# A change to a kernel

A Trainium2 kernel in Tile. Each change is traced through the code before it is run; then its result is given, and at the end why.

## The inputs

From the reference program:

~~~python
D_MODEL = 2048
BATCH = 1
SEQ = 256
DEPTH = 1
DEC_BATCH = 1
DEC_SEQ = 64
PAST_LEN = 512
CHUNK = 64
ATTN_WIDTH = 1024
SGU_WIDTH = 1024
HEAD_DIM = 64
N_HEADS = ATTN_WIDTH // HEAD_DIM
N_KV_HEADS = 2
GQA_GROUP = N_HEADS // N_KV_HEADS
WINDOW = 128
N_BAND = WINDOW // CHUNK
N_BUCKETS = 32
MAX_DISTANCE = 128
SGU_CHUNK = 128
SGU_GROUPS = 8
SGU_GROUP_CH = SGU_WIDTH // SGU_GROUPS
D_FF = 4 * D_MODEL
KV_WIDTH = N_KV_HEADS * HEAD_DIM
IN_WIDTH = ATTN_WIDTH + 2 * KV_WIDTH + 2 * SGU_WIDTH
EPS = 1e-6
NEG_INF = -1e30
kernel_name = 'hymba_swa_sink_gmlp_stream_step'
_drawn_inputs = setup_inputs
def setup_inputs(seed: int = 0) -> dict:
    key = jax.random.key(seed)
    ks = jax.random.split(key, 20)
    f32 = jnp.float32
    cache_len = min(WINDOW, PAST_LEN)
    def nrm(k, shape, scale):
        return jax.random.normal(k, shape, f32) * scale
    def gain(k, shape):
        return 1.0 + 0.05 * jax.random.normal(k, shape, f32)
    return {
        'x_prompt': nrm(ks[0], (BATCH, SEQ, D_MODEL), 1.0),
        'x_sample': nrm(ks[1], (DEC_BATCH, DEC_SEQ, D_MODEL), 1.0),
        'cache_attn_k': nrm(ks[2], (DEPTH, DEC_BATCH, cache_len, N_KV_HEADS, HEAD_DIM), 1.0),
        'cache_attn_v': nrm(ks[3], (DEPTH, DEC_BATCH, cache_len, N_KV_HEADS, HEAD_DIM), 1.0),
        'rel_bias_table': nrm(ks[4], (N_BUCKETS, N_HEADS), 0.5),
        'ln_mix_g': gain(ks[5], (DEPTH, D_MODEL)),
        'w_in': nrm(ks[6], (DEPTH, D_MODEL, IN_WIDTH), D_MODEL ** -0.5),
        'q_norm_g': gain(ks[7], (DEPTH, HEAD_DIM)),
        'k_norm_g': gain(ks[8], (DEPTH, HEAD_DIM)),
        'attn_sinks': nrm(ks[9], (DEPTH, N_KV_HEADS, GQA_GROUP), 0.5),
        'sgu_norm_g': gain(ks[10], (DEPTH, SGU_WIDTH)),
        'sgu_w': nrm(ks[11], (DEPTH, SGU_GROUPS, SGU_CHUNK, SGU_CHUNK), SGU_CHUNK ** -0.5),
        'sgu_b': 1.0 + 0.1 * jax.random.normal(ks[12], (DEPTH, SGU_GROUPS, SGU_CHUNK), f32),
        'out_norm_attn_g': gain(ks[13], (DEPTH, ATTN_WIDTH)),
        'out_norm_sgu_g': gain(ks[14], (DEPTH, SGU_WIDTH)),
        'w_out': nrm(ks[15], (DEPTH, ATTN_WIDTH + SGU_WIDTH, D_MODEL), (ATTN_WIDTH + SGU_WIDTH) ** -0.5),
        'ln_ffn_g': gain(ks[16], (DEPTH, D_MODEL)),
        'w_ffn_up': nrm(ks[17], (DEPTH, D_MODEL, D_FF), D_MODEL ** -0.5),
        'w_ffn_down': nrm(ks[18], (DEPTH, D_FF, D_MODEL), D_FF ** -0.5),
    }
def setup_inputs(seed=0):
    import zlib
    import numpy as np
    out = dict(_drawn_inputs(seed))
    spreads = {}
    factors = {'attn_sinks': 8.0}
    for name, (base, spread) in spreads.items():
        noise = np.random.default_rng([zlib.crc32(name.encode()), seed]).standard_normal(out[name].shape)
        drawn = base * np.exp(spread * noise) if base else spread * noise
        out[name] = __import__('jax').numpy.asarray(drawn.astype(out[name].dtype))
    for name, factor in factors.items():
        out[name] = (out[name] * factor).astype(out[name].dtype)
    return out
~~~

## The kernel

This version passes the check below.

~~~python
from contextlib import ExitStack, nullcontext
import concourse.bass as bass
import concourse.tile as tile
from concourse import mybir
from concourse._compat import with_exitstack
from concourse.masks import make_identity
F32 = mybir.dt.float32
F32R = mybir.dt.float32r
I32 = mybir.dt.int32
AF = mybir.ActivationFunctionType
ALU = mybir.AluOpType
AX = mybir.AxisListType
P = 128
T = 320
TP = 384
TT = [(0, 128), (128, 128), (256, 64)]
DM = 2048
KT = DM // P
DFF = 8192
FB = 16
EPS = 1e-6
GELU_A = 0.044715
GELU_S = 0.7978845608028654
HD = 64
@with_exitstack
def hymba_step_kernel(ctx: ExitStack, tc: tile.TileContext, i, o):
    nc = tc.nc
    const = ctx.enter_context(tc.tile_pool(name="const", bufs=1))
    actp = ctx.enter_context(tc.tile_pool(name="actp", bufs=2))
    wp = ctx.enter_context(tc.tile_pool(name="wp", bufs=3))
    sm = ctx.enter_context(tc.tile_pool(name="sm", bufs=2))
    phase1 = ExitStack()
    at = phase1.enter_context(tc.tile_pool(name="at", bufs=2))
    dram = ctx.enter_context(tc.tile_pool(name="dram", bufs=1, space=bass.MemoryType.DRAM))
    ps_acc = ctx.enter_context(tc.tile_pool(name="ps_acc", bufs=2, space=bass.MemoryType.PSUM))
    ps_sc = ctx.enter_context(tc.tile_pool(name="ps_sc", bufs=1, space=bass.MemoryType.PSUM))
    ps_m = ctx.enter_context(tc.tile_pool(name="ps_m", bufs=2, space=bass.MemoryType.PSUM))
    def misc():
        return ps_m.tile([P, 512], F32, name="misc", tag="misc")
    def score_bank(p, name="s_ps"):
        return ps_sc.tile([P, 512], F32, name=f"{name}{p}", tag=f"s{p}")
    def big(name):
        return actp.tile([P, KT, T], F32R, name=name, tag="A", bufs=2)
    def blk(name, shape, dt=F32):
        return actp.tile(shape, dt, name=name, tag="B", bufs=6)
    xv = i["xT"].rearrange("(kt p) t -> p kt t", p=P)
    xT = const.tile([P, KT, T], F32, name="xT")
    cols = const.tile([P, 58], F32, name="cols")
    g_mix, g_ffn = cols[:, 0:16], cols[:, 16:32]
    g_oa, g_os = cols[:, 32:40], cols[:, 40:48]
    g_q, g_k = cols[:, 48:49], cols[:, 49:50]
    g_sv = cols[:, 50:58]
    tab = const.tile([32, 16], F32, name="tab")
    oneh = sm.tile([32, 255], F32, name="oneh", tag="w1", bufs=3)
    nc.scalar.dma_start(out=cols, in_=i["cols"])
    idle = sm.tile([P, 256], F32, name="idle", tag="w1", bufs=3)
    nc.vector.memset(idle, 0.0)
    ident = const.tile([P, P], F32, name="ident")
    make_identity(nc, ident)
    nhalf = const.tile([P, 16], F32, name="nhalf")
    nc.vector.memset(nhalf, -0.5)
    warm = const.tile([P, 1], F32, name="warm")
    nc.scalar.activation(out=warm, in_=nhalf[:, 0:1], func=AF.Exp)
    warm_ps = misc()
    for _ in range(3):
        nc.tensor.matmul(out=warm_ps[:, 0:256], lhsT=idle[:, 0:128], rhs=idle[:, 0:256], start=True, stop=True)
    inv_1k = const.tile([P, 1], F32, name="inv_1k")
    nc.vector.memset(inv_1k, 1.0 / 1024)
    mean_dm = const.tile([P, P], F32R, name="mean_dm")
    nc.gpsimd.memset(mean_dm.bitcast(F32), 1.0 / DM)
    mean_1k = const.tile([P, P], F32R, name="mean_1k")
    nc.gpsimd.memset(mean_1k.bitcast(F32), 1.0 / 1024)
    mean_hd = const.tile([P, P], F32R, name="mean_hd")
    nc.gpsimd.memset(mean_hd.bitcast(F32), 0.0)
    for h in range(2):
        nc.gpsimd.memset(mean_hd[h * HD:(h + 1) * HD, h * HD:(h + 1) * HD].bitcast(F32), 1.0 / HD)
    hone = const.tile([P, 2], F32, name="hone")
    nc.vector.memset(hone, 0.0)
    nc.vector.memset(hone[0:HD, 0:1], 1.0)
    nc.vector.memset(hone[HD:P, 1:2], 1.0)
    loads, between, rests, steps, narrow, carry = [], [], [], [], [], []
    def load(out, in_):
        for o_, i_ in [(out, in_)] + [between.pop(0) for _ in range(min(4, len(between)))]:
            with tc.issue_after(loads[-1].ins) if loads else nullcontext():
                loads.append(nc.sync.dma_start(out=o_, in_=i_))
    def halves(raw, hi, lo, pinned=False):
        pin = tc.keep_in_program_order if pinned else lambda ins: ins
        return (pin(nc.scalar.activation(out=hi, in_=raw, func=AF.Copy)).ins,
                pin(nc.vector.tensor_tensor(out=lo, in0=raw, in1=hi.bitcast(F32), op=ALU.subtract)).ins)
    def w_tiles():
        return (wp.tile([P, 4, 256], F32R, name="w_hi", tag="w_hi", bufs=3),
                wp.tile([P, 4, 256], F32R, name="w_lo", tag="w_lo", bufs=3))
    def products(w, k0, nk, c0, ps, rh, rl, deep=None, between_pieces={}, halves_behind={}):
        wv = w.rearrange("(kt p) n -> p kt n", p=P)
        behind = carry.pop() if carry else None
        steps.clear()
        for a in range(0, nk, 4):
            raw = (deep or wp).tile([P, 4, 256], F32, name="w_raw", tag="w_raw")
            hi, lo = w_tiles()
            load(raw, wv[:, k0 + a:k0 + a + 4, c0:c0 + 256])
            with tc.issue_after(halves_behind[a // 4]()) if a // 4 in halves_behind else nullcontext():
                high, low = halves(raw, hi, lo)
            tail = isinstance(ps, list) and a + 4 == nk
            for k, g in [(k, g) for g in range(2) for k in range(4)] if tail else [(k, g) for k in range(4) for g in range(2)]:
                kk = a + k
                for x, (w_, r_) in enumerate(((hi, rh), (hi, rl), (lo, rh))):
                    out = ps[g][:, 0:T] if isinstance(ps, list) else ps[:, g, 0:T]
                    with tc.issue_after(behind) if behind else nullcontext():
                        mm = nc.tensor.matmul(out=out, lhsT=w_[:, k, g * P:(g + 1) * P], rhs=r_(kk),
                                              start=(kk == 0 and x == 0), stop=(kk == nk - 1 and x == 2))
            steps.append((high, low, mm.ins))
            if a // 4 in between_pieces:
                with tc.issue_after(mm.ins):
                    between_pieces[a // 4]()
                    behind = narrow[-1]
                if a + 4 == nk:
                    carry.append(behind)
    def sums(name):
        return sm.tile([P, T], F32, name=name, tag="ssq", bufs=2)
    def acc_tile():
        return ps_acc.tile([P, 2, 512], F32, name="acc", tag="acc")
    def product(w, k0, nk, c0, rh, rl, deep=None, apart=False, **kw):
        ps = [misc(), misc()] if apart else acc_tile()
        products(w, k0, nk, c0, ps, rh, rl, deep=deep, **kw)
        return ps
    def rstd_rows(sq, weight, eps):
        st = misc()
        for t in range(3):
            mm = nc.tensor.matmul(out=st[:, t:t + 1], lhsT=sq[:, t * P:(t + 1) * P], rhs=weight, start=True, stop=True)
        narrow.append(mm.ins)
        r = sm.tile([P, 3], F32, name="r_rows", tag="r_rows")
        nc.vector.tensor_scalar(out=r, in0=st[:, 0:3], scalar1=eps, scalar2=None, op0=ALU.add)
        rs = sm.tile([P, 3], F32, name="rs_rows", tag="rs_rows")
        nc.gpsimd.tensor_tensor(out=rs, in0=r, in1=nhalf[:, 0:3], op=ALU.pow)
        return rs
    def rstd(acc, mean, eps, out):
        hl = sm.tile([P, 2, T], F32R, name="n_hl", tag="w2", bufs=4)
        hi, lo = hl[:, 0], hl[:, 1]
        nc.scalar.activation(out=hi, in_=acc, func=AF.Copy)
        rests.append(nc.vector.tensor_tensor(out=lo, in0=acc, in1=hi.bitcast(F32), op=ALU.subtract).ins)
        ps = misc()
        nc.tensor.matmul(out=ps[:, 0:T], lhsT=mean, rhs=hi, start=True, stop=False)
        narrow.append(nc.tensor.matmul(out=ps[:, 0:T], lhsT=mean, rhs=lo, start=False, stop=True).ins)
        xt = sm.tile([P, 2, T], F32, name="n_xt", tag="w2", bufs=4)
        x, t = xt[:, 0], xt[:, 1]
        nc.vector.tensor_scalar(out=x, in0=ps[:, 0:T], scalar1=eps, scalar2=3e38, op0=ALU.add, op1=ALU.min)
        nc.vector.tensor_scalar(out=out.bitcast(I32), in0=x.bitcast(I32), scalar1=-0.5, scalar2=float(0x5F3759DF),
                                op0=ALU.mult, op1=ALU.add)
        for _ in range(3):
            nc.vector.tensor_tensor(out=t, in0=out, in1=out, op=ALU.mult)
            nc.vector.scalar_tensor_tensor(out=t, in0=t, scalar=-0.5, in1=x, op0=ALU.mult, op1=ALU.mult)
            nc.vector.scalar_tensor_tensor(out=out, in0=t, scalar=1.5, in1=out, op0=ALU.add, op1=ALU.mult)
        return out
    def spread(rs, out):
        bc = misc()
        for t, (t0, n) in enumerate(TT):
            mm = nc.tensor.matmul(out=bc[:, t0:t0 + n], lhsT=rs[:, t:t + 1].to_broadcast([P, P]),
                                  rhs=ident[:, 0:n], start=True, stop=True)
        narrow.append(mm.ins)
        nc.vector.tensor_copy(out=out, in_=bc[:, 0:T])
        return out
    def rstd_b(name):
        return sm.tile([P, T], F32, name=name, tag="rstd_b", bufs=2)
    def split(src, g, hi, lo, pinned=False):
        pin = tc.keep_in_program_order if pinned else lambda ins: ins
        pin(nc.scalar.activation(out=hi, in_=src, func=AF.Copy, scale=g))
        pin(nc.vector.scalar_tensor_tensor(out=lo, in0=src, scalar=g, in1=hi.bitcast(F32), op0=ALU.mult,
                                           op1=ALU.subtract))
    XH, XL = big("XH"), big("XL")
    xh, xl = (lambda k: XH[:, k]), (lambda k: XL[:, k])
    w_in = i["w_in"]
    qT = blk("qT", [P, 5, 8, 64])
    ao = blk("ao", [P, 8, T])
    kv_ps = acc_tile()
    q0_ps = [score_bank(g, "q0_ps") for g in range(2)]
    wv = w_in.rearrange("(kt p) n -> p kt n", p=P)
    for a, n in [(a, 1) for a in range(8)] + [(a, 2) for a in range(8, KT, 2)]:
        if a % 4 == 0:
            ahead = blk("w_first", [P, 2, 4, 256])
        raw = ahead[:, :, a % 4:a % 4 + n]
        load(xT[:, a:a + n], xv[:, a:a + n])
        for k in range(n if a else 0):
            load(raw[:, :, k], wv[:, a + k, 0:2048].rearrange("p (j c) -> p j c", j=2)[:, :, 0:256])
        for k in range(a, a + n):
            split(xT[:, k], g_mix[:, k:k + 1], XH[:, k], XL[:, k], pinned=True)
        hi, lo = [t.rearrange("p (j k) c -> p j k c", j=2)[:, :, 0:n] for t in w_tiles()]
        if a:
            high, low = halves(raw, hi, lo, pinned=True)
        else:
            for j in range(2):
                load(raw[:, j, 0], wv[:, 0, j * 1024:j * 1024 + 256])
                high, low = halves(raw[:, j, 0], hi[:, j, 0], lo[:, j, 0], pinned=True)
        for x, (w_, r_) in enumerate(((hi, xh), (hi, xl), (lo, xh))):
            for j, k, g in [(j, k, g) for j in range(2) for k in range(n) for g in range(2)]:
                ps = q0_ps[g] if j == 0 else kv_ps[:, g]
                mm = nc.tensor.matmul(out=ps[:, 0:T], lhsT=w_[:, j, k, g * P:(g + 1) * P], rhs=r_(a + k),
                                      start=(a + k == 0 and x == 0), stop=(a + k == KT - 1 and x == 2))
        steps.append((high, low, mm.ins))
        if a == 2:
            between.extend(((oneh, i["onehot"]), (tab, i["table"])))
        if a == 5:
            b_ps = misc()
            with tc.issue_after(mm.ins):
                nc.tensor.matmul(out=b_ps[0:16, 0:255], lhsT=tab, rhs=oneh, start=True, stop=True)
        if a == 7:
            b_row = sm.tile([16, 255], F32, name="b_row", tag="w1", bufs=3)
            with tc.issue_after(low):
                nc.vector.tensor_copy(out=b_row, in_=b_ps[0:16, 0:255])
            b_dram = dram.tile([16, 15, 255], F32, name="b_dram")
            nc.gpsimd.dma_start(out=b_dram, in_=b_row[:, None, :].to_broadcast([16, 15, 255]))
    kvx = blk("kvx", [P, 768])
    kn = kvx[:, 0:448]
    vT = kvx[:, 448:768]
    nc.sync.dma_start(out=kn[:, 256:384], in_=i["ckT"])
    kzv = blk("kzv", [P, 2176])
    kz = kzv[:, 0:896].rearrange("p (h k) -> p h k", h=2)
    vz = kzv[:, 896:1664].rearrange("p (x h d) -> p x h d", x=6, h=2)
    cv = i["cv"].rearrange("k (h d) -> k h d", h=2)
    vC = vz[:, 5]
    between.append((vC[0:96], cv[0:96]))
    sinks = at.tile([P, 8], F32, name="sinks", bufs=1)
    nc.sync.dma_start(out=sinks, in_=i["sinks"])
    sgb = at.tile([P, 8, P], F32, name="sgb", bufs=1)
    wsT = at.tile([P, 8, P], F32, name="wsT", bufs=1)
    bias = at.tile([P, 2, 4, 192], F32, name="bias", bufs=1)
    HS = 15 * 255
    for hh in range(2):
        for p in range(2):
            for j in range(4):
                src = bass.AP(tensor=b_dram.tensor, offset=b_dram.offset + (4 * j + 2 * hh + p) * HS + 63,
                              ap=[[247, 8], [254, 8], [1, 192]])
                between.append((bias[hh * HD:(hh + 1) * HD, p, j], src))
    between.append((sgb.rearrange("p g i -> p (g i)"), i["sgu_b"].to_broadcast([P, 1024])))
    between.append((wsT, i["sgu_wT"]))
    ssq2 = sm.tile([P, 2, T], F32, name="ssq2", tag="w2", bufs=4)
    for k in range(0, KT, 2):
        sq = sm.tile([P, 2, T], F32, name="sq2", tag="w2", bufs=4) if k else ssq2
        with tc.issue_after(steps[min(8 + k // 2, 11)][0]):
            nc.scalar.activation(out=sq, in_=xT[:, k:k + 2], func=AF.Square)
        if k:
            nc.vector.tensor_tensor(out=ssq2, in0=ssq2, in1=sq, op=ALU.add)
    ssq = sums("ssq")
    nc.vector.tensor_tensor(out=ssq, in0=ssq2[:, 0], in1=ssq2[:, 1], op=ALU.add)
    kv = sm.tile([P, 2, T], F32, name="kv", tag="w2", bufs=4)
    with tc.issue_after(steps[-1][0]):
        nc.scalar.activation(out=kv, in_=kv_ps[:, :, 0:T], func=AF.Copy)
    rk, rx = rstd_b("rk"), rstd_b("rx")
    rq = at.tile([P, 4, 10], F32, name="rq", bufs=1)
    def evict_q(g, q_ps):
        qg = qT[:, :, 2 * g:2 * g + 2]
        rx_b = rx.rearrange("p (b t) -> p b t", b=5)
        if g == 0:
            for a in range(2):
                nc.vector.tensor_tensor(out=qg[:, :, a], in0=q_ps[a][:, 0:T].rearrange("p (b t) -> p b t", b=5),
                                        in1=rx_b, op=ALU.mult)
        else:
            nc.vector.tensor_tensor(out=qg.rearrange("p b a t -> p a b t"),
                                    in0=q_ps[:, :, 0:T].rearrange("p a (b t) -> p a b t", b=5),
                                    in1=rx_b[:, None].to_broadcast([P, 2, 5, 64]), op=ALU.mult)
        sq = sm.tile([P, 5, 2, 64], F32, name="qsq", tag="w2", bufs=4)
        nc.scalar.activation(out=sq, in_=qg, func=AF.Square)
        return sq
    def norm_q(g, sq):
        st = misc()
        for b in range(5):
            mm = nc.tensor.matmul(out=st[:, 2 * b:2 * b + 2], lhsT=sq[:, b].rearrange("p a t -> p (a t)"), rhs=hone,
                                  start=True, stop=True)
        narrow.append(mm.ins)
        r = at.tile([P, 10], F32, name="r_q", tag="r_q")
        nc.vector.tensor_scalar(out=r, in0=st[:, 0:10], scalar1=HD * EPS, scalar2=None, op0=ALU.add)
        nc.gpsimd.tensor_tensor(out=rq[:, g], in0=r, in1=nhalf[:, 0:10], op=ALU.pow)
    vn = {t0: vz[:, x] for x, t0 in enumerate((0, 96, 64, 160, 224))}
    def values(*xs):
        for x in xs:
            t0, n = ((0, 128), (96, 96), (64, 96), (160, 96), (224, 96))[x]
            vps = misc()
            narrow.append(nc.tensor.transpose(out=vps[0:n, 0:P], in_=vT[:, t0:t0 + n], identity=ident).ins)
            nc.vector.tensor_copy(out=vn[t0][0:n], in_=vps[0:n, 0:P].rearrange("k (h d) -> k h d", h=2))
    q1_ps = product(w_in, 0, KT, 256, xh, xl, between_pieces={0: lambda: rstd(ssq, mean_dm, EPS, rx)},
                    halves_behind={2: lambda: rests[-1]})
    zk = kv[:, 0]
    nc.vector.tensor_tensor(out=zk, in0=zk, in1=rx, op=ALU.mult)
    nc.vector.tensor_tensor(out=vT, in0=kv[:, 1], in1=rx, op=ALU.mult)
    ksq = sums("ksq")
    nc.scalar.activation(out=ksq, in_=zk, func=AF.Square)
    q0_sq = evict_q(0, q0_ps)
    q1_sq = []
    def first_norms():
        rstd(ksq, mean_hd, EPS, rk)
        norm_q(0, q0_sq)
        q1_sq.append(evict_q(1, q1_ps))
    def keys():
        for dst, c in ((kn[:, 0:256], slice(0, 256)), (kn[:, 384:448], slice(256, 320))):
            nc.vector.scalar_tensor_tensor(out=dst, in0=zk[:, c], scalar=g_k, in1=rk[:, c], op0=ALU.mult, op1=ALU.mult)
        for h in range(2):
            hs = slice(h * HD, (h + 1) * HD)
            nc.vector.tensor_scalar(out=kz[hs, h], in0=kn[hs], scalar1=g_q[hs], scalar2=None, op0=ALU.mult)
        nc.gpsimd.dma_start(out=kz[HD:P, 0], in_=kz[0:HD, 0])
        nc.gpsimd.dma_start(out=kz[0:HD, 1], in_=kz[HD:P, 1])
        nc.gpsimd.dma_start(out=o["kpT"], in_=kn[:, 128:256])
        nc.gpsimd.dma_start(out=o["ksT"], in_=kn[:, 384:448])
        nc.gpsimd.dma_start(out=o["vpT"], in_=vT[:, 128:256])
        nc.gpsimd.dma_start(out=o["vsT"], in_=vT[:, 256:320])
        values(0, 1)
    q2_ps = product(w_in, 0, KT, 512, xh, xl,
                    between_pieces={0: first_norms, 1: lambda: norm_q(1, q1_sq[0]), 2: keys,
                                    3: lambda: values(2, 3)})
    q2_sq = evict_q(2, q2_ps)
    blocks = [
        (0, 0, 64, 128, [(vn[0], 128)]),
        (64, 0, 128, 64, [(vn[0], 128)]),
        (128, 0, 192, 0, [(vn[0], 96), (vn[96], 96)]),
        (192, 64, 192, 0, [(vn[64], 96), (vn[160], 96)]),
        (256, 256, 192, 0, [(vC, 96), (vn[224], 96)]),
    ]
    sinks_pj = sinks.rearrange("x (p j) -> x p j", p=2)
    units = [(b, kv) for kv in range(2) for b in range(5)]
    probs, turned = {}, {}
    room = blk("vnat", [P, 2560])
    vnat = room[:, 0:2048].rearrange("p (t c) -> p t c", t=2)
    pts = [kzv[:, 1664:2176], room[:, 2048:2560]]
    def scores(u):
        blk_, kv = units[u]
        q0, k0, nk, b0, parts = blocks[blk_]
        js = slice(2 * kv, 2 * kv + 2)
        s_ps = [score_bank(p) for p in range(2)]
        for j in range(2):
            a = 2 * (2 * kv + j)
            for p in range(2):
                hs = slice(p * HD, (p + 1) * HD)
                mm = nc.tensor.matmul(out=s_ps[p][:, j * nk:(j + 1) * nk],
                                      lhsT=qT[hs, blk_, a:a + 2].rearrange("p a t -> p (a t)"),
                                      rhs=kz[hs, kv, k0:k0 + nk], start=True, stop=True)
        narrow.append(mm.ins)
        s = at.tile([P, 2, 2, 192], F32, name="s", tag="s", bufs=3)
        if nk < P:
            nc.gpsimd.memset(s[:, :, :, nk:P], 0.0)
        for p in range(2):
            for j in range(2):
                c = 2 * blk_ + p
                nc.vector.scalar_tensor_tensor(out=s[:, p, j, 0:nk], in0=s_ps[p][:, j * nk:(j + 1) * nk],
                                               scalar=rq[:, 2 * kv + j, c:c + 1],
                                               in1=bias[:, p, 2 * kv + j, b0:b0 + nk], op0=ALU.mult, op1=ALU.add)
        m = at.tile([P, 2, 2], F32, name="m", tag="m")
        nc.vector.tensor_reduce(out=m, in_=s[:, :, :, 0:nk], axis=AX.X, op=ALU.max)
        sk = sinks_pj[:, :, js]
        nc.vector.tensor_tensor(out=m, in0=m, in1=sk, op=ALU.max)
        nm = at.tile([P, 2, 2], F32, name="nm", tag="nm")
        nc.vector.tensor_scalar(out=nm, in0=m, scalar1=-1.0, scalar2=None, op0=ALU.mult)
        es = at.tile([P, 2, 2], F32, name="es", tag="es")
        nc.vector.tensor_tensor(out=es, in0=sk, in1=m, op=ALU.subtract)
        nc.scalar.activation(out=es, in_=es, func=AF.Exp)
        den = at.tile([P, 2, 2], F32, name="den", tag="den")
        for p in range(2):
            for j in range(2):
                nc.scalar.activation(out=s[:, p, j, 0:nk], in_=s[:, p, j, 0:nk], func=AF.Exp, bias=nm[:, p, j:j + 1],
                                     accum_out=den[:, p, j:j + 1])
        nc.vector.tensor_tensor(out=den, in0=den, in1=es, op=ALU.add)
        nc.vector.reciprocal(out=den, in_=den)
        nc.gpsimd.tensor_tensor(out=s[:, :, :, 0:nk], in0=s[:, :, :, 0:nk],
                                in1=den[:, :, :, None].to_broadcast([P, 2, 2, nk]), op=ALU.mult)
        probs[u] = s
    def turn(u):
        s, parts = probs.pop(u), blocks[units[u][0]][4]
        turned[u] = []
        for x, (v, n) in enumerate(parts):
            c = sum(n_ for _, n_ in parts[:x])
            pt = pts[x]
            pt_ps = misc()
            for p in range(2):
                for j in range(2):
                    mm = nc.tensor.transpose(out=pt_ps[0:n, (2 * p + j) * P:(2 * p + j + 1) * P],
                                             in_=s[:, p, j, c:c + n], identity=ident)
            nc.vector.tensor_copy(out=pt[0:n], in_=pt_ps[0:n])
            turned[u].append((pt, v, n))
        narrow.append(mm.ins)
    def values_of(u):
        blk_, kv = units[u]
        q0, parts = blocks[blk_][0], turned.pop(u)
        o_ps = score_bank(0, "o_ps") if u > 6 else misc()
        for x, (pt, v, n) in enumerate(parts):
            for p in range(2):
                mm = nc.tensor.matmul(out=o_ps[p * HD:(p + 1) * HD, 0:256], lhsT=v[0:n, kv],
                                      rhs=pt[0:n, p * 256:(p + 1) * 256], start=(x == 0), stop=(x == len(parts) - 1))
        narrow.append(mm.ins)
        nc.scalar.activation(out=ao[:, 4 * kv:4 * kv + 4, q0:q0 + 64],
                             in_=o_ps[:, 0:256].rearrange("p (a q) -> p a q", a=4), func=AF.Copy)
    def attend(i):
        for stage, u in ((values_of, i - 3), (scores, i), (turn, i - 2)):
            if 0 <= u < 10:
                with tc.issue_after(narrow[-1]):
                    stage(u)
    def last_values_part():
        values(4)
        nc.gpsimd.dma_start(out=vn[224][0:32], in_=cv[96:P])
    q3_ps = product(w_in, 0, KT, 768, xh, xl,
                    between_pieces={0: last_values_part, 1: lambda: (norm_q(2, q2_sq), attend(0)), 3: lambda: attend(1)})
    q3_sq = evict_q(3, q3_ps)
    def add_square(acc, src, first):
        if first:
            nc.scalar.activation(out=acc[:, 0:T], in_=src, func=AF.Square)
        else:
            sq = sm.tile([P, T], F32, name="sq", tag="w1", bufs=3)
            nc.scalar.activation(out=sq, in_=src, func=AF.Square)
            nc.gpsimd.tensor_tensor(out=acc[:, 0:T], in0=acc[:, 0:T], in1=sq, op=ALU.add)
    def gelu2(ps, out):
        z = sm.tile([P, 2, T], F32, name="z", tag="w2", bufs=4)
        nc.vector.tensor_tensor(out=z, in0=ps[:, :, 0:T], in1=rx[:, None, :].to_broadcast([P, 2, T]), op=ALU.mult)
        c = sm.tile([P, 2, T], F32, name="gc", tag="w2", bufs=4)
        nc.scalar.activation(out=c, in_=z, func=AF.Square)
        nc.vector.tensor_scalar(out=c, in0=c, scalar1=GELU_A, scalar2=1.0, op0=ALU.mult, op1=ALU.add)
        nc.gpsimd.tensor_tensor(out=c, in0=c, in1=z, op=ALU.mult)
        nc.scalar.activation(out=c, in_=c, func=AF.Tanh, scale=GELU_S)
        nc.vector.scalar_tensor_tensor(out=out, in0=c, scalar=1.0, in1=z, op0=ALU.add, op1=ALU.mult)
    gv = blk("gv", [P, 8, T])
    def sums_rows(name):
        t = at.tile([P, TP], F32, name=name, tag="ssq_rows", bufs=1)
        nc.gpsimd.memset(t[:, T:TP], 0.0)
        return t
    acc_v = sums_rows("acc_v")
    for g in range(4):
        v_ps = product(w_in, 0, KT, 2304 + g * 256, xh, xl, between_pieces={
            1: lambda: (norm_q(3, q3_sq) if g == 0 else None, attend(2 * g + 2)), 3: lambda: attend(2 * g + 3)})
        gelu2(v_ps, gv[:, 2 * g:2 * g + 2])
        for a in range(2 * g, 2 * g + 2):
            add_square(acc_v, gv[:, a], a == 0)
            nc.gpsimd.tensor_scalar(out=gv[:, a], in0=gv[:, a], scalar1=g_sv[:, a:a + 1], scalar2=None, op0=ALU.mult)
    nc.gpsimd.memset(wsT[HD:P, :, 0:HD], 0.0)
    vnat_s = at.tile([P, 1024], F32, name="vnat_s", bufs=1)
    nc.gpsimd.memset(vnat_s[HD:P], 0.0)
    rv = []
    def banks(n):
        return [misc() if x < 2 else score_bank(3 - x, "g_ps") for x in range(n)]
    def by_rows(*ths):
        for (t, h), vps in zip(ths, banks(len(ths))):
            t0, n = TT[t]
            for a in range(4):
                mm = nc.tensor.transpose(out=vps[0:n, a * P:(a + 1) * P], in_=gv[:, 4 * h + a, t0:t0 + n],
                                         identity=ident)
            dst = vnat[:, t] if t < 2 else vnat_s[0:HD]
            nc.scalar.activation(out=dst[:, h * 512:(h + 1) * 512], in_=vps[0:n], func=AF.Copy,
                                 scale=rv[0][0:n, t:t + 1])
        narrow.append(mm.ins)
        if ths[-1] == (2, 1):
            nc.gpsimd.dma_start(out=o["sgu_v"], in_=vnat_s[0:HD])
    def spatial(*gs):
        for g, sp_ps in zip(gs, banks(len(gs))):
            cs = slice(g * P, (g + 1) * P)
            for b in range(2):
                nc.tensor.matmul(out=sp_ps[:, b * P:(b + 1) * P], lhsT=vnat[:, b, cs], rhs=wsT[:, g], start=True,
                                 stop=True)
            mm = nc.tensor.matmul(out=sp_ps[:, 256:T], lhsT=vnat_s[:, cs], rhs=wsT[:, g, 0:HD], start=True, stop=True)
            nc.vector.tensor_tensor(out=gv[:, g, 0:256].rearrange("p (b i) -> p b i", b=2),
                                    in0=sp_ps[:, 0:256].rearrange("p (b i) -> p b i", b=2),
                                    in1=sgb[:, g, None, :].to_broadcast([P, 2, P]), op=ALU.add)
            nc.vector.tensor_tensor(out=gv[:, g, 256:T], in0=sp_ps[:, 256:T], in1=sgb[:, g, 0:HD], op=ALU.add)
        narrow.append(mm.ins)
    def rows_norm():
        rv.append(rstd_rows(acc_v, inv_1k, 4 * EPS))
    acc_s = sums("acc_s")
    rs_a, rm_a = [], rstd_b("rm_a")
    u_pieces = {
        0: {1: lambda: attend(10), 3: lambda: attend(11)},
        1: {0: rows_norm, 1: lambda: (attend(12), by_rows((0, 0), (1, 0), (2, 0))),
            2: lambda: by_rows((0, 1), (1, 1), (2, 1)), 3: lambda: spatial(0, 1, 2, 3)},
        2: {1: lambda: spatial(4, 5, 6, 7)},
        3: {0: lambda: rs_a.append(rstd_rows(acc_a, inv_1k, EPS)), 2: lambda: spread(rs_a[0], rm_a)}}
    gus = {}
    def gate(g):
        sp = gv[:, 2 * g:2 * g + 2]
        nc.vector.scalar_tensor_tensor(out=sp, in0=sp, scalar=0.5, in1=gus[g], op0=ALU.mult, op1=ALU.mult)
        for a in range(2 * g, 2 * g + 2):
            add_square(acc_s, gv[:, a], a == 0)
            nc.scalar.activation(out=SH[:, a], in_=gv[:, a], func=AF.Copy, scale=g_os[:, a:a + 1])
    for g in range(4):
        u_ps = product(w_in, 0, KT, 1280 + g * 256, xh, xl, between_pieces=u_pieces.get(g, {}))
        if g == 0:
            acc_a = sums_rows("acc_a")
            AH, AL = blk("AH", [P, 8, T], F32R), blk("AL", [P, 8, T], F32R)
        for x in range(2):
            a, (high, low, _) = 2 * g + x, steps[2 * x + 1]
            with tc.issue_after(high), tc.issue_after(low):
                split(ao[:, a], g_oa[:, a:a + 1], AH[:, a], AL[:, a])
        for x, a in enumerate(range(3 * g, min(3 * g + 3, 8))):
            with tc.issue_after(steps[x][0]):
                add_square(acc_a, ao[:, a], a == 0)
        if g:
            if g == 1:
                SH = blk("SH", [P, 8, T], F32R)
            gate(g - 1)
        gus[g] = sm.tile([P, 2, T], F32, name="gu", tag="w2", bufs=4)
        gelu2(u_ps, gus[g])
    gate(3)
    phase1.close()
    wf = ctx.enter_context(tc.tile_pool(name="wf", bufs=7))
    SL = blk("SL", [P, 8, T], F32R)
    H2H, H2L = big("H2H"), big("H2L")
    acc_x = sums("acc_x")
    rm_s = rstd_b("rm_s")
    for half, (hi, lo, rm) in enumerate(((AH, AL, rm_a), (SH, SL, rm_s))):
        for g in range(8):
            ps = product(i["w_out"], 8 * half, 8, g * 256, lambda k: hi[:, k], lambda k: lo[:, k], wf)
            t = sm.tile([P, 2, T], F32, name="to", tag="w2", bufs=4)
            nc.vector.tensor_tensor(out=t, in0=ps[:, :, 0:T], in1=rm[:, None, :].to_broadcast([P, 2, T]), op=ALU.mult)
            x1 = xT[:, 2 * g:2 * g + 2]
            nc.vector.tensor_tensor(out=x1, in0=x1, in1=t, op=ALU.add)
            if half == 0:
                with tc.issue_after(steps[0][1]):
                    nc.vector.scalar_tensor_tensor(out=SL[:, g], in0=gv[:, g], scalar=g_os[:, g:g + 1],
                                                   in1=SH[:, g].bitcast(F32), op0=ALU.mult, op1=ALU.subtract)
            if half == 0 and g == 2:
                rstd(acc_s, mean_1k, EPS, rm_s)
            if half == 1:
                for k in range(2 * g, 2 * g + 2):
                    split(xT[:, k], g_ffn[:, k:k + 1], H2H[:, k], H2L[:, k])
                    add_square(acc_x, xT[:, k], k == 0)
    r2 = rstd(acc_x, mean_dm, EPS, rstd_b("r2"))
    hh_, hl_ = (lambda k: H2H[:, k]), (lambda k: H2L[:, k])
    yv = o["yT"].rearrange("(kt p) t -> p kt t", p=P)
    nb = DFF // (FB * P)
    for b in range(nb):
        FH = [blk(f"FH{h}", [P, 8, T], F32R) for h in range(2)]
        FL = [blk(f"FL{h}", [P, 8, T], F32R) for h in range(2)]
        for g in range(FB // 2):
            ps = product(i["w_up"], 0, KT, (b * FB + 2 * g) * P, hh_, hl_, wf)
            t = sm.tile([P, 2, T], F32, name="tf", tag="w2", bufs=4)
            nc.vector.scalar_tensor_tensor(out=t, in0=ps[:, :, 0:T], scalar=0.0, in1=r2[:, None, :].to_broadcast([P, 2, T]),
                                           op0=ALU.max, op1=ALU.mult)
            nc.scalar.activation(out=t, in_=t, func=AF.Square)
            fs = slice(2 * (g % 4), 2 * (g % 4) + 2)
            fh, fl = FH[g // 4][:, fs], FL[g // 4][:, fs]
            nc.scalar.activation(out=fh, in_=t, func=AF.Copy)
            nc.vector.tensor_tensor(out=fl, in0=t, in1=fh.bitcast(F32), op=ALU.subtract)
        fh_, fl_ = (lambda k: FH[k // 8][:, k % 8]), (lambda k: FL[k // 8][:, k % 8])
        for g in range(8):
            last, end = b == nb - 1, b == nb - 1 and g == 7
            ps = product(i["w_down"], b * FB, FB, g * 256, fh_, fl_, wf, apart=end)
            parts = [(slice(2 * g, 2 * g + 2), slice(0, T), ps[:, :, 0:T])] if not end else \
                [(2 * g, slice(0, T), ps[0][:, 0:T])] + \
                [(2 * g + 1, c, ps[1][:, c]) for c in (slice(0, T // 2), slice(T // 2, T))]
            for a, c, p in parts:
                nc.vector.tensor_tensor(out=xT[:, a, c], in0=xT[:, a, c], in1=p, op=ALU.add)
                if last:
                    nc.sync.dma_start(out=yv[:, a, c], in_=xT[:, a, c])
def _onehot():
    import numpy as np
    lo = [0, 1, 2, 3, 4, 5, 6, 7, 8, 12, 16, 23, 32, 46, 64, 91]
    e = np.zeros((32, 255), np.float32)
    for m in range(255):
        n = 191 - m
        b = max(x for x in range(16) if lo[x] <= abs(n))
        e[b + (16 if n < 0 else 0), m] = 1.0
    return e
_OUTS = {"yT": [2048, 320], "kpT": [128, 128], "ksT": [128, 64], "vpT": [128, 128], "vsT": [128, 64],
         "sgu_v": [64, 1024]}
def kernel(**inputs):
    import numpy as np
    import concourse.bacc as _bacc
    from concourse.bass_utils import run_bass_kernel_spmd as _run
    f = {k: np.asarray(v) for k, v in inputs.items()}
    c = np.ascontiguousarray
    def col(g, n):
        return g.reshape(n, 128).T
    sink = f["attn_sinks"][0].reshape(4, 2, 2)
    feeds = {
        "xT": c(np.concatenate([f["x_prompt"][0], f["x_sample"][0]], 0).T),
        "cols": c(np.concatenate([
            col(f["ln_mix_g"][0], 16), col(f["ln_ffn_g"][0], 16),
            col(f["out_norm_attn_g"][0], 8), col(f["out_norm_sgu_g"][0], 8),
            np.tile(f["q_norm_g"][0], 2)[:, None], np.tile(f["k_norm_g"][0], 2)[:, None],
            col(f["sgu_norm_g"][0], 8)], 1)),
        "ckT": c(f["cache_attn_k"][0, 0].reshape(128, 128).T),
        "cv": c(f["cache_attn_v"][0, 0].reshape(128, 128)),
        "sinks": c(np.repeat(sink.transpose(1, 2, 0).reshape(2, 8), 64, 0)),
        "onehot": _onehot(),
        "table": c(f["rel_bias_table"]),
        "sgu_b": c(f["sgu_b"][0].reshape(1, 1024)),
        "sgu_wT": c(f["sgu_w"][0].transpose(2, 0, 1)),
        "w_in": c(f["w_in"][0]),
        "w_out": c(f["w_out"][0]),
        "w_up": c(f["w_ffn_up"][0]),
        "w_down": c(f["w_ffn_down"][0]),
    }
    nc = _bacc.Bacc("TRN2", target_bir_lowering=False, num_devices=1)
    i = {k: nc.dram_tensor("in_" + k, v.shape, mybir.dt.from_np(v.dtype), kind="ExternalInput").ap()
         for k, v in feeds.items()}
    o = {k: nc.dram_tensor("out_" + k, s, F32, kind="ExternalOutput").ap() for k, s in _OUTS.items()}
    with tile.TileContext(nc, schedule_with_timeline_sim=True) as tc:
        hymba_step_kernel(tc, i, o)
    r = _run(nc, [{"in_" + k: v for k, v in feeds.items()}], core_ids=[0]).results[0]
    g = {k: np.asarray(r["out_" + k]) for k in _OUTS}
    y = c(g["yT"].T)
    def heads(a):
        return c(a.T).reshape(1, 1, a.shape[1], 2, 64)
    return (y[0:256].reshape(1, 256, 2048), y[256:320].reshape(1, 64, 2048),
            heads(g["kpT"]), heads(g["vpT"]), heads(g["ksT"]), heads(g["vsT"]),
            g["sgu_v"].reshape(1, 1, 64, 1024))
~~~

## The check

Each version is built for the chip and then run in the instruction-level simulator with its race detector on. The run must end, and the outputs must be finite and agree with the reference within bounds. A version can fail by a data race, a semaphore race, a deadlock, NaN or inf, wrong values, a read of memory that it has not written, or a refusal by the build. The simulator fills memory that was never written with NaN and refuses most reads of bytes that still belong to an earlier tile. Tile gives a tile its slot at its first write; tiles of one tag take their slots in the order in which the code first writes them, while other ready work may be reordered; a deadlock over slots is found when the kernel is built.

## Change 1, to the kernel above

~~~diff
--- before.py
+++ after.py
@@ -212,12 +212,11 @@
     kn = kvx[:, 0:448]
     vT = kvx[:, 448:768]
     nc.sync.dma_start(out=kn[:, 256:384], in_=i["ckT"])
-    kzv = blk("kzv", [P, 2176])
+    kzv = blk("kzv", [P, 2432])
     kz = kzv[:, 0:896].rearrange("p (h k) -> p h k", h=2)
     vz = kzv[:, 896:1664].rearrange("p (x h d) -> p x h d", x=6, h=2)
     cv = i["cv"].rearrange("k (h d) -> k h d", h=2)
-    vC = vz[:, 5]
-    between.append((vC[0:96], cv[0:96]))
+    between.append((vz[:, 5], cv))
     sinks = at.tile([P, 8], F32, name="sinks", bufs=1)
     nc.sync.dma_start(out=sinks, in_=i["sinks"])
     sgb = at.tile([P, 8, P], F32, name="sgb", bufs=1)
@@ -269,13 +268,19 @@
         r = at.tile([P, 10], F32, name="r_q", tag="r_q")
         nc.vector.tensor_scalar(out=r, in0=st[:, 0:10], scalar1=HD * EPS, scalar2=None, op0=ALU.add)
         nc.gpsimd.tensor_tensor(out=rq[:, g], in0=r, in1=nhalf[:, 0:10], op=ALU.pow)
-    vn = {t0: vz[:, x] for x, t0 in enumerate((0, 96, 64, 160, 224))}
+    v0, v64, v128, v192, v256, vC = (vz[:, x] for x in range(6))
     def values(*xs):
         for x in xs:
-            t0, n = ((0, 128), (96, 96), (64, 96), (160, 96), (224, 96))[x]
+            v, t0, twice = ((v0, 0, False), (v64, 64, False), (v128, 128, True), (v192, 192, True), (v256, 256, True))[x]
             vps = misc()
-            narrow.append(nc.tensor.transpose(out=vps[0:n, 0:P], in_=vT[:, t0:t0 + n], identity=ident).ins)
-            nc.vector.tensor_copy(out=vn[t0][0:n], in_=vps[0:n, 0:P].rearrange("k (h d) -> k h d", h=2))
+            for h in range(2 if twice else 1):
+                if twice:
+                    mm = nc.tensor.matmul(out=vps[h * HD:(h + 1) * HD, 0:P], lhsT=vT[:, t0:t0 + HD], rhs=ident,
+                                          start=True, stop=True)
+                else:
+                    mm = nc.tensor.transpose(out=vps[:, 0:P], in_=vT[:, t0:t0 + P], identity=ident)
+            narrow.append(mm.ins)
+            nc.vector.tensor_copy(out=v, in_=vps[:, 0:P].rearrange("k (h d) -> k h d", h=2))
     q1_ps = product(w_in, 0, KT, 256, xh, xl, between_pieces={0: lambda: rstd(ssq, mean_dm, EPS, rx)},
                     halves_behind={2: lambda: rests[-1]})
     zk = kv[:, 0]
@@ -307,21 +312,20 @@
                                     3: lambda: values(2, 3)})
     q2_sq = evict_q(2, q2_ps)
     blocks = [
-        (0, 0, 64, 128, [(vn[0], 128)]),
-        (64, 0, 128, 64, [(vn[0], 128)]),
-        (128, 0, 192, 0, [(vn[0], 96), (vn[96], 96)]),
-        (192, 64, 192, 0, [(vn[64], 96), (vn[160], 96)]),
-        (256, 256, 192, 0, [(vC, 96), (vn[224], 96)]),
+        (0, 0, 64, 128, v0, None),
+        (64, 0, 128, 64, v0, None),
+        (128, 0, 192, 0, v0, v128),
+        (192, 64, 192, 0, v64, v192),
+        (256, 256, 192, 0, vC, v256),
     ]
     sinks_pj = sinks.rearrange("x (p j) -> x p j", p=2)
     units = [(b, kv) for kv in range(2) for b in range(5)]
-    probs, turned = {}, {}
-    room = blk("vnat", [P, 2560])
-    vnat = room[:, 0:2048].rearrange("p (t c) -> p t c", t=2)
-    pts = [kzv[:, 1664:2176], room[:, 2048:2560]]
+    probs = {}
+    vnat = blk("vnat", [P, 2048]).rearrange("p (t c) -> p t c", t=2)
+    pts = [kzv[:, 1664:2432].rearrange("k (p c) -> k p c", p=2), at.tile([P, 2, 384], F32, name="pt1", bufs=1)]
     def scores(u):
         blk_, kv = units[u]
-        q0, k0, nk, b0, parts = blocks[blk_]
+        q0, k0, nk, b0 = blocks[blk_][0:4]
         js = slice(2 * kv, 2 * kv + 2)
         s_ps = [score_bank(p) for p in range(2)]
         for j in range(2):
@@ -331,8 +335,8 @@
                 mm = nc.tensor.matmul(out=s_ps[p][:, j * nk:(j + 1) * nk],
                                       lhsT=qT[hs, blk_, a:a + 2].rearrange("p a t -> p (a t)"),
                                       rhs=kz[hs, kv, k0:k0 + nk], start=True, stop=True)
-        narrow.append(mm.ins)
-        s = at.tile([P, 2, 2, 192], F32, name="s", tag="s", bufs=3)
+        last = mm
+        s = at.tile([P, 2, 2, 192], F32, name="s", tag="s", bufs=2)
         if nk < P:
             nc.gpsimd.memset(s[:, :, :, nk:P], 0.0)
         for p in range(2):
@@ -360,41 +364,47 @@
         nc.gpsimd.tensor_tensor(out=s[:, :, :, 0:nk], in0=s[:, :, :, 0:nk],
                                 in1=den[:, :, :, None].to_broadcast([P, 2, 2, nk]), op=ALU.mult)
         probs[u] = s
-    def turn(u):
-        s, parts = probs.pop(u), blocks[units[u][0]][4]
-        turned[u] = []
-        for x, (v, n) in enumerate(parts):
-            c = sum(n_ for _, n_ in parts[:x])
-            pt = pts[x]
-            pt_ps = misc()
+        return last
+    def attend(i):
+        t, v = i - 2, i - 3
+        t, v = t if 0 <= t < 10 else None, v if 0 <= v < 10 else None
+        two = t is not None and blocks[units[t][0]][5] is not None
+        if t is not None or v is not None:
+            bank = [misc(), misc()]
+        def behind(mms):
+            with tc.issue_after(narrow[-1]):
+                narrow.append([mm() for mm in mms][-1].ins)
+        if t is not None:
+            s = probs.pop(t)
+            behind([lambda p=p, j=j: nc.tensor.transpose(out=bank[p][:, j * P:(j + 1) * P], in_=s[:, p, j, 0:P],
+                                                         identity=ident) for p in range(2) for j in range(2)])
+        if two:
+            behind([lambda p=p, j=j: nc.tensor.matmul(out=bank[p][j * HD:(j + 1) * HD, 256:384], lhsT=s[:, p, j, P:192],
+                                                      rhs=ident, start=True, stop=True)
+                    for p in range(2) for j in range(2)])
+        if v is not None:
+            blk_, kv = units[v]
+            q0, va, vb = (blocks[blk_][x] for x in (0, 4, 5))
+            pt = pts[v % 2]
+            out = lambda p, j: bank[j][p * HD:(p + 1) * HD, 384:512]
+            behind([lambda p=p, j=j: nc.tensor.matmul(out=out(p, j), lhsT=va[:, kv], rhs=pt[:, p, j * P:(j + 1) * P],
+                                                      start=True, stop=vb is None) for j in range(2) for p in range(2)])
+            if vb is not None:
+                hs = [slice(j * HD, (j + 1) * HD) for j in range(2)]
+                behind([lambda p=p, j=j: nc.tensor.matmul(out=out(p, j), lhsT=vb[hs[j], kv], rhs=pt[hs[j], p, 256:384],
+                                                          start=False, stop=True) for p in range(2) for j in range(2)])
+        if i < 10:
+            behind([lambda: scores(i)])
+        if v is not None:
+            for j in range(2):
+                nc.scalar.activation(out=ao[:, 4 * kv + 2 * j:4 * kv + 2 * j + 2, q0:q0 + 64],
+                                     in_=bank[j][:, 384:512].rearrange("p (a q) -> p a q", a=2), func=AF.Copy)
+        if t is not None:
             for p in range(2):
-                for j in range(2):
-                    mm = nc.tensor.transpose(out=pt_ps[0:n, (2 * p + j) * P:(2 * p + j + 1) * P],
-                                             in_=s[:, p, j, c:c + n], identity=ident)
-            nc.vector.tensor_copy(out=pt[0:n], in_=pt_ps[0:n])
-            turned[u].append((pt, v, n))
-        narrow.append(mm.ins)
-    def values_of(u):
-        blk_, kv = units[u]
-        q0, parts = blocks[blk_][0], turned.pop(u)
-        o_ps = score_bank(0, "o_ps") if u > 6 else misc()
-        for x, (pt, v, n) in enumerate(parts):
-            for p in range(2):
-                mm = nc.tensor.matmul(out=o_ps[p * HD:(p + 1) * HD, 0:256], lhsT=v[0:n, kv],
-                                      rhs=pt[0:n, p * 256:(p + 1) * 256], start=(x == 0), stop=(x == len(parts) - 1))
-        narrow.append(mm.ins)
-        nc.scalar.activation(out=ao[:, 4 * kv:4 * kv + 4, q0:q0 + 64],
-                             in_=o_ps[:, 0:256].rearrange("p (a q) -> p a q", a=4), func=AF.Copy)
-    def attend(i):
-        for stage, u in ((values_of, i - 3), (scores, i), (turn, i - 2)):
-            if 0 <= u < 10:
-                with tc.issue_after(narrow[-1]):
-                    stage(u)
-    def last_values_part():
-        values(4)
-        nc.gpsimd.dma_start(out=vn[224][0:32], in_=cv[96:P])
+                n = 384 if two else 256
+                nc.vector.tensor_copy(out=pts[t % 2][:, p, 0:n], in_=bank[p][:, 0:n])
     q3_ps = product(w_in, 0, KT, 768, xh, xl,
-                    between_pieces={0: last_values_part, 1: lambda: (norm_q(2, q2_sq), attend(0)), 3: lambda: attend(1)})
+                    between_pieces={0: lambda: values(4), 1: lambda: (norm_q(2, q2_sq), attend(0)), 3: lambda: attend(1)})
     q3_sq = evict_q(3, q3_ps)
     def add_square(acc, src, first):
         if first:
~~~

### Trace

1. Hunks in order.
 - `kzv` grows from 2176 to 2432 floats (tag B). The cache-value DMA now fills all 128 rows of `vz[:, 5]`.
 - `values` writes five full-height tiles. v128, v192 and v256 hold their 64 keys twice, by two matmuls against `ident`.
 - `blocks` carries a 128-key part and an optional 64-key part. `room` becomes `vnat` (2048). `pts` becomes a kzv slice plus a new `pt1` in `at`. `probs` stays and `turned` goes.
 - `scores` returns its last matmul, and `s` drops from 3 buffers to 2.
 - `turn`, `values_of` and `last_values_part` go. `attend` puts transposes, second parts and outputs of two units into two `misc` banks.

2. Space. Tag B slots are sized by the largest tile, 2560 floats (`qT`, `ao`, `gv`), so 2432 and 2048 both fit. In `at`, `s` loses one buffer of 2·2·192·4 = 3072 B, and `pt1` adds 2·384·4 = 3072 B. The net is zero.

3. Does the tag B order still resolve with six slots? First writes run: four `w_first`, `kvx`, `kzv`, `qT`, `ao` (attend(3)), `gv`, `AH`/`AL` (after u product 0), `vnat` (by_rows in u product 1), `SH`. At `AH`, `kvx` has finished (values(4) and the output DMAs), and `qT` was last read by scores(9). Live tiles are then `kzv`, `ao`, `gv`, leaving three slots for `AH`, `AL` and `vnat`. `SH` needs a seventh: `kzv` is last read in attend(12), which precedes `by_rows` and waits on none of these tiles. No cycle arises.

4. Values. For x=2, `vT[:, 128:192]` is lhsT with K=128, M=64; times `ident` this gives 64 keys by 128 columns at partitions 0..63, then again at 64..127. x=4 ends at column 320, the edge of `vT`. v0 and v64 transpose columns 0..127 and 64..191. All 128 rows are written before `tensor_copy(out=v, ...)`. The DMA pair `(vz[:, 5], cv)` has [128,2,64] on both sides. No row of v is left unwritten.

5. Key ranges. Block 2 (k0=0, nk=192) uses v0 plus v128, keys 0..191. Block 3 (k0=64) uses v64 plus v192, keys 64..255. Block 4 reads kn 256..447, cache then new, matched by `vC` and v256. Block 0 has nk=64; the memset of `s[:, :, :, 64:128]` gives zero probability to v0 rows 64..127, which are finite. Block 1 is exact at 128.

6. Layout through the transpose. `bank[p][:, j*P:(j+1)*P]` holds key by query (a,t). The second part places keys of j at partitions j·64.., columns 256..383. The pair `vb[hs[j], kv]` and `pt[hs[j], p, 256:384]` therefore contracts the right 64 keys, both operands starting at partition 0 or 64. Output (p,j) lands at `bank[j][p*64:.., 384:512]`, and the eviction sends it to `ao[:, 4*kv+2*j+a]`. The old column order (j,a,q) in `ao[:, 4*kv:4*kv+4]` gives the same index.

7. Attend by trip.
 - i=0,1: no bank, scores only.
 - i=2: t=0, v=None; four transposes, scores, then n=256 copies to `pts[0]`.
 - i=4: t=2, v=1; transposes, second parts, va from `pts[1]`, scores(4). The later copy goes to `pts[0]`, which v=1 does not read.
 - i=5: v=2 reads `pts[0]` columns 0..383, all copied at i=4 with n=384; t=3 then fills `pts[1]`.
 - i=12: t=None, v=9; only the outputs.
 Every pt column read was copied one trip earlier.

8. Can a start flag clear an open sum? The Trainium skill's PSUM page says `first_mm` clears bits for the whole bank in the quadrants written. Bank columns 0..383 are written with start first. Then va starts (p=0,j=0) in bank 0 quadrants 0-1, (1,0) in bank 0 quadrants 2-3, and likewise bank 1. After that, vb adds with start=False. `behind` chains the groups through `narrow[-1]`, and transposes and second parts become ready from the same `s`. Between va and vb no start falls in the same bank and quadrant. Scores use banks s0 and s1.

9. Row tiles. The vb matmuls with K=64 run on row tile j. The Trainium skill's PSUM page warns that writes from different row tiles must not meet in one bank. Row tile 0 writes only `bank[0]` and row tile 1 only `bank[1]`, by the `bank[j]` in `out`. The preceding va matmuls have K=128 and occupy both row halves. In the same column tile, vb shares rows with va; in the other column tile it writes other partitions. This is the least familiar concurrency, but the placement by j separates the tiles.

10. Two readers on one bank. ScalarE reads `bank[j][:, 384:512]` and VectorE reads `bank[p][:, 0:n]`; the two would collide if simultaneous. Both go through the same tile object, and Tile orders any two engines on one bank of a tensor, disjoint columns included. The copies thus follow the evictions, and both follow the PE writes.

11. Slots of `misc` and `s`. Both `misc` buffers are held together within one attend, with no third `misc` asked for inside. Their releases need the evictions and copies, which need no later PE work. scores(i) writes the `s` slot of unit i-2, whose transposes precede scores(i) in the chain: at i=2 unit 0 is read first, at i=9 unit 7. The score banks wait only on the VectorE reads of scores(i-1), whose `s` slot was freed in attend(i-1). No deadlock follows.

12. Names and removed code. `o_ps` in a score bank is gone, and `g_ps` keeps its tags. `probs.pop(t)` finds unit t, since scores(t) ran two trips earlier. `narrow` ends each attend with scores or the last output matmul, so `behind = narrow[-1]` in `products` stays valid. The removed tail DMA into `vn[224]` takes only its own 32 rows with it; v256 no longer needs them.

13. Weighing. No fault followed from any place. The riskiest access is the pair of accumulations sharing banks with transposes and row tiles; `bank[j][p * HD:(p + 1) * HD, 384:512]` together with the `behind` chain closes it. The forecast is that the version passes, with remaining doubt on PSUM bank concurrency.

Verdict before the run: it passes the check (chance of passing: 79 in 100).

### Result

The version passed the check.

## Why change 1 passed

A near version failed with a data race:

~~~text
PsumBankConflict: PSUM bank conflict (core 0): PE WRITE(misc_1408) and the earlier PE WRITE(misc_1408) both use PSUM bank 7, partitions 0-31, and nothing orders them: the earlier instruction is PE instruction #759 and engine PE is only synchronized with PE instructions through #696. PSUM collision: two Tensor Engine matmuls from different row tiles (stationary operands at SBUF partitions 0 and 64, tiling mode 64x64) write the same PSUM bank quadrant (partitions 0-63 and 0-63) without ordering. The PE array runs different row tiles of one tiling mode concurrently; on trn2 this is NRT error 1004 (PSUM_COLLISION) at 4 or more fp32 columns per matmul and silently wrong sums at 1-2 columns.
[cut]
~~~

From that version to this one (the hunks that bear on the fault; 2 others are left out):

~~~diff
--- before.py
+++ after.py
@@ -367,51 +365,43 @@
                                 in1=den[:, :, :, None].to_broadcast([P, 2, 2, nk]), op=ALU.mult)
         probs[u] = s
+        return last
     def attend(i):
         t, v = i - 2, i - 3
-        if 0 <= t < 10:
-            (p0, p1), s = pts[t % 2], probs.pop(t)
-            first = misc()
+        t, v = t if 0 <= t < 10 else None, v if 0 <= v < 10 else None
+        two = t is not None and blocks[units[t][0]][5] is not None
+        if t is not None or v is not None:
+            bank = [misc(), misc()]
+        def behind(mms):
             with tc.issue_after(narrow[-1]):
-                for p in range(2):
-                    for j in range(2):
-                        mm = nc.tensor.transpose(out=first[:, (2 * p + j) * P:(2 * p + j + 1) * P],
-                                                 in_=s[:, p, j, 0:P], identity=ident)
-            nc.vector.tensor_copy(out=p0, in_=first)
-            narrow.append(mm.ins)
-        two = 0 <= t < 10 and blocks[units[t][0]][5] is not None
-        if two or 0 <= v < 10:
-            second = misc()
+                narrow.append([mm() for mm in mms][-1].ins)
+        if t is not None:
+            s = probs.pop(t)
+            behind([lambda p=p, j=j: nc.tensor.transpose(out=bank[p][:, j * P:(j + 1) * P], in_=s[:, p, j, 0:P],
+                                                         identity=ident) for p in range(2) for j in range(2)])
         if two:
-            with tc.issue_after(narrow[-1]):
-                for p in range(2):
-                    for j in range(2):
-                        mm = nc.tensor.matmul(out=second[j * HD:(j + 1) * HD, p * P:(p + 1) * P],
-                                              lhsT=s[:, p, j, P:192], rhs=ident, start=True, stop=True)
-            narrow.append(mm.ins)
-        if 0 <= v < 10:
-            values_of(v, second[:, 256:512])
-        if two:
-            nc.vector.tensor_copy(out=p1, in_=second[:, 0:256])
+            behind([lambda p=p, j=j: nc.tensor.matmul(out=bank[p][j * HD:(j + 1) * HD, 256:384], lhsT=s[:, p, j, P:192],
+                                                      rhs=ident, start=True, stop=True)
+                    for p in range(2) for j in range(2)])
+        if v is not None:
+            blk_, kv = units[v]
+            q0, va, vb = (blocks[blk_][x] for x in (0, 4, 5))
+            pt = pts[v % 2]
+            out = lambda p, j: bank[j][p * HD:(p + 1) * HD, 384:512]
+            behind([lambda p=p, j=j: nc.tensor.matmul(out=out(p, j), lhsT=va[:, kv], rhs=pt[:, p, j * P:(j + 1) * P],
+                                                      start=True, stop=vb is None) for j in range(2) for p in range(2)])
+            if vb is not None:
+                hs = [slice(j * HD, (j + 1) * HD) for j in range(2)]
+                behind([lambda p=p, j=j: nc.tensor.matmul(out=out(p, j), lhsT=vb[hs[j], kv], rhs=pt[hs[j], p, 256:384],
+                                                          start=False, stop=True) for p in range(2) for j in range(2)])
         if i < 10:
-            with tc.issue_after(narrow[-1]):
-                scores(i)
-    def values_of(u, o_ps):
-        blk_, kv = units[u]
-        q0, va, vb = (blocks[blk_][x] for x in (0, 4, 5))
-        p0, p1 = pts[u % 2]
-        with tc.issue_after(narrow[-1]):
+            behind([lambda: scores(i)])
+        if v is not None:
+            for j in range(2):
+                nc.scalar.activation(out=ao[:, 4 * kv + 2 * j:4 * kv + 2 * j + 2, q0:q0 + 64],
+                                     in_=bank[j][:, 384:512].rearrange("p (a q) -> p a q", a=2), func=AF.Copy)
+        if t is not None:
             for p in range(2):
-                mm = nc.tensor.matmul(out=o_ps[p * HD:(p + 1) * HD], lhsT=va[:, kv], rhs=p0[:, p * 256:(p + 1) * 256],
-                                      start=True, stop=vb is None)
-        if vb is not None:
-            with tc.issue_after(mm.ins):
-                for p in range(2):
-                    for j in range(2):
-                        js = slice(j * HD, (j + 1) * HD)
-                        mm = nc.tensor.matmul(out=o_ps[p * HD:(p + 1) * HD, j * P:(j + 1) * P], lhsT=vb[js, kv],
-                                              rhs=p1[js, p * P:(p + 1) * P], start=False, stop=True)
-        narrow.append(mm.ins)
-        nc.scalar.activation(out=ao[:, 4 * kv:4 * kv + 4, q0:q0 + 64],
-                             in_=o_ps.rearrange("p (a q) -> p a q", a=4), func=AF.Copy)
+                n = 384 if two else 256
+                nc.vector.tensor_copy(out=pts[t % 2][:, p, 0:n], in_=bank[p][:, 0:n])
     q3_ps = product(w_in, 0, KT, 768, xh, xl,
                     between_pieces={0: lambda: values(4), 1: lambda: (norm_q(2, q2_sq), attend(0)), 3: lambda: attend(1)})
~~~

The likeliest place to break was the set of 64-key matmuls. `lhsT=vb[hs[j], kv]` starts at SBUF partition 0 for j=0 and 64 for j=1, so the two j run as different row tiles. The PSUM page of the Trainium skill states that different row tiles may not write one bank at the same time, and that software must keep them apart.

What keeps it right is `out = lambda p, j: bank[j][p * HD:(p + 1) * HD, 384:512]`: the row tile index picks the bank. Row tile 0 writes only `bank[0]` and row tile 1 only `bank[1]`; the two p within a bank share a row tile and differ in column tile.

The near version wrote both j into one bank, `o_ps[p * HD:(p + 1) * HD, j * P:(j + 1) * P]`, where `o_ps` was `second[:, 256:512]`. Its message names that: stationary operands at partitions 0 and 64, tiling mode 64x64, both writing partitions 0-63 of bank 7, unordered. The ids' source lines are not printed, but those operands and that shape likely mean p=0, j=0 against p=0, j=1. Disjoint columns did not help, since the rule goes by bank and quadrant.

The trace in hindsight. Step 9 decided it: `bank[j]` separates the row tiles, which is what the near version lacked.

Step 5 is false in one place: "Block 4 reads kn 256..447". Its tuple `(256, 256, 192, 0, vC, v256)` reads `kz`, made from kn columns 256..447; the range is right, the tile is `kz`.

Step 11 leaves out that attends 10 to 12 issue no scores, which changes nothing for slots.

Step 10 rests on Tile ordering two engines on one bank of a tensor. The pass settles, for the checker, the doubt about bank concurrency left in step 13. It shows nothing about a chip.

To carry over. When matmuls of one tiling mode with stationary operands at different SBUF start partitions (here 0 and 64) are packed into shared PSUM tiles, write the same quadrants and have nothing ordering them, check that the row tile index selects the bank, because disjoint columns of one bank do not separate row tiles.
